# A change to a kernel

A Trainium2 kernel in Tile for eight cores. Each change is traced through the code before it is run; then its result is given, and at the end why.

## The inputs

From the reference program:

~~~python
D_MODEL = 1024
BATCH = 1
SEQ = 1024
DEPTH = 1
CTX_LEN = 256
GRID_W = 64
EPS = 1e-6
N_MOD = 6
A_WIDTH = D_MODEL
A_GROUPS = 8
A_GROUP_DIM = A_WIDTH // A_GROUPS
A_CHUNK = 128
B_HEADS = 4
B_DK = D_MODEL // 2 // B_HEADS
B_DV = D_MODEL // B_HEADS
B_QK_WIDTH = B_HEADS * B_DK
B_V_WIDTH = B_HEADS * B_DV
GATE_RANK = 16
GATE_TEMP = 16.0
GLA_CHUNK = 64
D_FF = ((8 * D_MODEL // 3 + 255) // 256) * 256
IN_SIZES = (A_WIDTH, A_WIDTH, B_QK_WIDTH, B_QK_WIDTH, B_V_WIDTH, B_V_WIDTH,
            GATE_RANK, GATE_RANK, D_MODEL, D_MODEL)
kernel_name = "hybrid_gmlp_gla_diffusion_block"
_first_inputs = setup_float32
_narrow_inputs = setup_float32
~~~

The reference program's inputs, by name, type and shape, before any split over the cores:

~~~text
x: bfloat16 [1, 1024, 1024]
c: bfloat16 [1, 1024]
ctx: bfloat16 [1, 256, 1024]
c_ctx: bfloat16 [1024]
w_ada: bfloat16 [1, 1024, 6144]
b_ada: bfloat16 [1, 6144]
norm1_g: bfloat16 [1, 1024]
w_in: bfloat16 [1, 1024, 7200]
ln_v_g: bfloat16 [1, 1024]
ln_v_b: bfloat16 [1, 1024]
w_spatial: bfloat16 [1, 8, 128, 128]
b_spatial: bfloat16 [1, 8, 128]
w_alpha_f: bfloat16 [1, 16, 512]
b_alpha_f: bfloat16 [1, 512]
w_alpha_b: bfloat16 [1, 16, 512]
b_alpha_b: bfloat16 [1, 512]
gla_norm_g: bfloat16 [1, 1024]
w_branch_a: bfloat16 [1, 1024, 1024]
w_branch_b: bfloat16 [1, 1024, 1024]
w_out: bfloat16 [1, 1024, 1024]
norm2_g: bfloat16 [1, 1024]
w_ffn_in: bfloat16 [1, 1024, 5632]
w_ffn_out: bfloat16 [1, 2816, 1024]
final_norm_g: bfloat16 [1024]
~~~

## The kernel

This version passes the check below. Parts that the changes do not touch are left out, as marked.

~~~python
from contextlib import ExitStack
from concourse import mybir
import concourse.bass as bass
BF = mybir.dt.bfloat16
F32 = mybir.dt.float32
AF = mybir.ActivationFunctionType
ALU = mybir.AluOpType
AX = mybir.AxisListType
ALL8 = ("core_a", "core_b", "hbm")
GROUPS = [list(range(8))]
EPS = 1e-6
# ... lines 12 to 18 stand in the diff
        "c": (None, ALL8),
        "c_ctx": (ALL8,),
        "w_ada": (None, ALL8, None),
        "ln_v_g": (None, ALL8),
# ... lines 23 to 32 stand in the diff
    nc = tc.nc
    pid = nc.sync.partition_id()
    with (
        tc.sbuf_pool(name="const", bufs=1) as cp,
        tc.sbuf_pool(name="rot", bufs=2) as rp,
        tc.sbuf_pool(name="shared", bufs=1) as hp,
        tc.tile_pool(name="psum", bufs=1, space=bass.MemoryType.PSUM) as pp,
# ... lines 40 to 42 left out
    ):
        wp = stack.enter_context(tc.sbuf_pool(name="phase1", bufs=1, reuse_waits="tile"))
        bp = stackb.enter_context(tc.sbuf_pool(name="phase1b", bufs=1, reuse_waits="tile"))
        def mm_ps(name="mm", dt=F32, shape=(128, 512)):
            return pp.tile(list(shape), dt, name=name, tag="mm", bufs=3)
        xt = cp.tile([128, 1024], BF, name="xt")
        ct = wp.tile([32, 1024], BF, name="ct", tag="qT")
        cc = cp.tile([128, 2], BF, name="cc")
        wada = bp.tile([128, 2048], BF, name="wada", tag="hck")
# ... lines 52 to 57 stand in the diff
        nc.sync.dma_start(out=cc[:, 0:1], in_=ins["c"][0].unsqueeze(1))
        nc.sync.dma_start(out=xt[:], in_=ins["x"][0])
        nc.scalar.dma_start(out=cc[:, 1:2], in_=ins["c_ctx"][:].unsqueeze(1))
# ... lines 61 to 66 stand in the diff
        winv = bp.tile([128, 8, 384], BF, name="winv")
        winq = bp.tile([128, 8, 640], BF, name="winq")
        wv = ins["w_in"][0].rearrange("(k p) f -> p k f", p=128)
        hd = (pid // 2) * 128
        ow = pid * 128
        nc.sync.dma_start(out=wina[:], in_=wv[:, :, 5120:5152])
        nc.sync.dma_start(out=winv[:, :, 128:256], in_=wv[:, :, bass.ds(ow + 3072, 128)])
# ... lines 74 to 82 stand in the diff
        wfi, wfo = [], []
        si = ins["w_ffn_in"][0].rearrange("(k p) (two f) -> p k two f", p=128, two=2)
        so = ins["w_ffn_out"][0].rearrange("(f p) c -> p f c", p=128)
        def load_wfi(pool, after=None):
            j = len(wfi)
            n = fsizes[j]
            t = pool.tile([128, 8, 2, n * 128], BF, name=f"wfi{j}", tag=f"wfi{j % 5}")
            if after is not None:
                nc.gpsimd.tensor_copy(t[0:1, 0, 0, 0:1], after)
            for two in range(2):
                for h in range(2):
                    nc.sync.dma_start(out=t[:, 4 * h:4 * h + 4, two, :],
                                      in_=si[:, 4 * h:4 * h + 4, two, 512 * j:512 * j + n * 128])
            wfi.append(t)
        def load_wfo():
            j = len(wfo)
            n = (8, 8, 6)[j]
            t = hp.tile([128, n, 1024], BF, name=f"wfo{j}", tag=("w_branch_a", "w_branch_b", "w_out")[j])
# ... lines 101 to 103 left out
        def gated_loads(after):
            nc.gpsimd.tensor_copy(winv[0:1, 0, 0:1], after)
            nc.sync.dma_start(out=winv[:, :, 0:128], in_=wv[:, :, bass.ds(ow + 1024, 128)])
            for at, col in ((0, hd + 2048), (256, ow + 4096), (128, ow), (384, ow + 5152), (512, ow + 6176)):
                nc.sync.dma_start(out=winq[:, :, at:at + 128], in_=wv[:, :, bass.ds(col, 128)])
            nc.sync.dma_start(out=wada2[:], in_=ins["w_ada"][0][:, 2048:6144])
            nc.sync.dma_start(out=vec[56:64, :], in_=ins["norm2_g"][0].rearrange("(a b) -> a b", b=128))
            nc.sync.dma_start(out=vec[74:75, :], in_=ins["gla_norm_g"][:, :])
# ... lines 112 to 127 stand in the diff
        msuf = cp.tile([128, 2, 128], BF, name="msuf")
        mtot = cp.tile([128, 3], BF, name="mtot")
        nhalf = cp.tile([128, 8], F32, name="nhalf")
        ssx = cp.tile([128, 2], F32, name="ssx")
        nc.vector.memset(nhalf[:], -0.5)
        nc.gpsimd.affine_select(out=ident[:], in_=ones[:], pattern=[[-1, 128]], compare_op=ALU.is_equal,
                                fill=0.0, base=0, channel_multiplier=1)
        nc.gpsimd.affine_select(out=masks[:, 0, :], in_=ones[:], pattern=[[1, 128]], compare_op=ALU.is_ge,
# ... lines 136 to 145 stand in the diff
        def rsq(out, in_, scale):
            n = in_.shape[1]
            v = cp.tile([128, 8], F32, name="rsq_v", bufs=2)
            y = cp.tile([128, 8], F32, name="rsq_y", bufs=2)
            a = cp.tile([128, 8], F32, name="rsq_a", bufs=2)
            v, y, a = v[:, 0:n], y[:, 0:n], a[:, 0:n]
            nc.vector.tensor_scalar(v, in_, scale, EPS, op0=ALU.mult, op1=ALU.add)
            nc.vector.tensor_scalar(y.bitcast(mybir.dt.int32), v.bitcast(mybir.dt.int32), -0.5, 1597463007.0,
                                    op0=ALU.mult, op1=ALU.add)
            nc.vector.tensor_scalar(v, v, -0.5, None, op0=ALU.mult)
            for it in range(3):
# ... lines 157 to 164 stand in the diff
        hlm = wp.tile([128, 1024], BF, name="hlm", tag="e3")
        hc = bp.tile([128, 8, 256], BF, name="hc")
# ... lines 167 to 179 stand in the diff
            nc.vector.scalar_tensor_tensor(scrc[:], ct[:], 1.0, ct[:], op0=ALU.mult, op1=ALU.mult,
                                           accum_out=ssx[0:32, 1:2])
            powm(rsx[:, 0:1], ssx[:, 0:1], 1.0 / 1024)
            nc.vector.tensor_scalar(thc[:], thc[:], 0.5, 0.5, op0=ALU.mult, op1=ALU.add)
# ... lines 184 to 187 left out
            psa = mm_ps()
# ... lines 189 to 191 left out
            n0 = cl.remote_dma_broadcast_einops(ada1g[:], ada1[:], remote_sem=cl.sems[0], repeat="R p f -> S p R f")
# ... lines 193 to 196 left out
            n2 = cl.remote_dma_broadcast_einops(hl[:, :, 0:512], hlm[:, 0:512], remote_sem=cl.sems[2],
                                                repeat="R p f -> S p R f")
# ... lines 199 to 203 left out
            n1 = cl.remote_dma_broadcast_einops(hc[:], hcm[:].rearrange("p k t -> p (k t)"), remote_sem=cl.sems[1],
                                                repeat="R p f -> S p R f")
            n3 = cl.remote_dma_broadcast_einops(hl[:, :, 512:1024], hlm[:, 512:1024], remote_sem=cl.sems[3],
                                                repeat="R p f -> S p R f")
            nc.vector.tensor_scalar(msuf[:], masks[:], -1.0, 1.0, op0=ALU.mult, op1=ALU.add)
            nc.vector.tensor_copy(mcum[:], masks[:])
            nc.vector.tensor_scalar(mcum[0:64, 0, :], masks[0:64, 0, :], 1.0, None, op0=ALU.subtract)
            nc.vector.tensor_scalar(mcum[64:128, 1, :], masks[64:128, 1, :], 1.0, None, op0=ALU.subtract)
            nc.vector.memset(mtot[:], 1.0)
            nc.vector.memset(mtot[64:128, 0:1], 0.0)
            nc.vector.memset(mtot[0:64, 2:3], 0.0)
            psv = pp.tile([128, 128], BF, name="psv", tag="mm", bufs=3)
# ... lines 216 to 266 stand in the diff
        qT = wp.tile([128, 1024], BF, name="qT", tag="qT")
        def zbank(b0):
            ps = pp.tile([128, 512], F32, name="z", tag="kk", bufs=2)
            for i in range(2):
                nc.tensor.matmul(ps[:, i * 256:(i + 1) * 256], afab[:, (b0 + i) * 128:(b0 + i + 1) * 128], walpha[:],
                                 start=True, stop=True)
            nc.scalar.activation(la[:, b0:b0 + 2, :, :].rearrange("p a b c -> p (a b c)"), ps[:], AF.Softplus, scale=-1.0)
        ps = mm_ps()
        for k in range(8):
            nc.tensor.matmul(ps[0:32, 0:256], wina[:, k, :], hck[:, k, :], start=(k == 0), stop=(k == 7))
        nc.vector.tensor_copy(afab[0:32, 0:256], ps[0:32, 0:256])
        ps = mm_ps()
        for b in range(2):
            for k in range(8):
# ... lines 281 to 294 stand in the diff
                for k in range(8):
                    nc.tensor.matmul(ps[:, r2 * 256:(r2 + 1) * 256], hl4[:, 2 * p + r2, k, :], winv[:, k, 0:256],
                                     start=(k == 0), stop=(k == 7))
# ... lines 298 to 304 stand in the diff
                nc.tensor.matmul(tot[:, d, b, :], la[:, b, d, :], mtot[:, d:d + 2], start=True, stop=True)
        ee = cp.tile([128, 2, N_BLK, 2], F32, name="ee")
        nc.scalar.activation(ee[:], tot[:], AF.Exp, scale=-1.0 / 16)
        kst = [wp.tile([128, N_BLK, 128], BF, name=f"kst{d}") for d in range(2)]
        kk = wp.tile([128, 8, 128], BF, name="kkt", tag="kkt")
        def k_state(b0, bn):
            for d in range(2):
                ps = mm_ps()
                o = ps[:, 0:bn * 128].rearrange("p (b c) -> p b c", b=bn)
                nc.tensor.matmul(o, msuf[:, d, :], la[:, b0:b0 + bn, d, :], start=True, stop=True)
                nc.scalar.activation(kst[d][:, b0:b0 + bn, :], o, AF.Exp, scale=-1.0 / 16)
# ... lines 316 to 329 stand in the diff
        order = [list(range(10)), [1, 0] + list(range(9, 1, -1))]
        def gla_step(s):
            ps = pp.tile([128, 2, 128], F32, name="kk", tag="kk", bufs=2)
            if s < 9:
                for d in range(2):
                    b = order[d][s]
                    nc.tensor.matmul(ps[:, d, :], kst[d][:, b, :], vnat(b), start=True, stop=True)
            for d in range(2):
                b = order[d][s]
                if s >= 2:
                    mid = ee[:, d, b, d:d + 1]
                    nc.scalar.activation(sall[d][:, b - 2, :], tprev[d][:], AF.Copy, scale=mid)
                if s == 9:
                    continue
                t = rp.tile([128, 128], F32, name=f"T{d}", bufs=3)
                if s == 0:
                    nc.vector.tensor_copy(t[:], ps[:, d, :])
                else:
                    nc.vector.scalar_tensor_tensor(t[:], tprev[d][:], ee[:, d, b, 1 - d:2 - d], ps[:, d, :],
                                                   op0=ALU.mult, op1=ALU.add)
                tprev[d] = t
        qdec = [wp.tile([128, 1024], BF, name=f"qdec{d}", tag=f"e{d}") for d in range(2)]
        kinv = [wp.tile([128, 1024], BF, name=f"kinv{d}", tag=f"e{2 + d}") for d in range(2)]
        def decays(g):
            sl = slice(g * 512, (g + 1) * 512)
            for d in range(2):
                ps = mm_ps()
                for b in range(4):
                    nc.tensor.matmul(ps[:, b * 128:(b + 1) * 128], la[:, 2 + 4 * g + b, d, :], mcum[:, d, :],
                                     start=True, stop=True)
                nc.scalar.activation(qdec[d][:, sl], ps[:], AF.Exp, scale=-1.0 / 16)
                nc.scalar.activation(kinv[d][:, sl], ps[:], AF.Exp, scale=1.0 / 16)
                nc.vector.tensor_tensor(kinv[d][:, sl], kinv[d][:, sl], kT[:, sl], ALU.mult)
        def proj_q(n):
            sl = slice(n * 512, (n + 1) * 512)
# ... lines 365 to 371 stand in the diff
        ada2g = cp.tile([128, 8, 32], F32, name="ada2g")
        wspT = cp.tile([128, 128], BF, name="wspT")
        A2A = "R P S F -> S P R F"
        def gla_att(d, g):
            ps = mm_ps()
            p3 = ps[:].rearrange("p (a b) -> p a b", a=4)
            h0, h1 = (slice(0, 64), slice(64, 128)) if d == 0 else (slice(64, 128), slice(0, 64))
            for b in range(4):
# ... lines 380 to 382 left out
                nc.tensor.matmul(p3[h0, b, h0], kb[:, h0], qb[:, h0], start=True, stop=True)
                nc.tensor.matmul(p3[:, b, h1], kb, qb[:, h1], start=True, stop=True)
            gl = slice(4 * g, 4 * g + 4)
            for hp_, hf in ((h0, h0), (slice(0, 128), h1)):
                nc.vector.tensor_tensor(attm[d][hp_, gl, hf], p3[hp_, :, hf],
# ... lines 388 to 411 stand in the diff
        uT, sr, th = late[:, 0, :], late[:, 1, :], late[:, 2, :]
        vln = late[:, 3, :].rearrange("p (r c) -> p r c", r=8)
        osq = th
        a2g = [wp.tile([128, 8, 128], BF, name=f"a2g{i}", tag=("kT", "la")[i]) for i in range(2)]
        a2a = wp.tile([128, 8, 128], BF, name="a2a", tag="qT")
        braw = wp.tile([128, 1024], BF, name="braw", tag="kkt")
        def proj_r(n):
            ps = proj(winq[:, :, 256:384], 128, n)
            sl = slice(n * 512, (n + 1) * 512)
            nc.scalar.activation(th[:, sl], ps, AF.Tanh, scale=0.5)
            nc.vector.scalar_tensor_tensor(sr[:, sl], th[:, sl], 1.0, ps, op0=ALU.add, op1=ALU.mult)
        def proj_u(n):
            nc.scalar.activation(uT[:, n * 512:(n + 1) * 512], proj(winq[:, :, 128:256], 128, n), AF.Gelu)
        def proj_g(gi, n):
            ps = proj(winq[:, :, 384 + gi * 128:512 + gi * 128], 128, n)
            tg = rp.tile([128, 512], BF, name="tg")
            nc.scalar.activation(tg[:], ps, AF.Tanh, scale=0.5)
            nc.vector.tensor_scalar(a2g[gi][:, 4 * n:4 * n + 4, :], tg[:].rearrange("p (r t) -> p r t", r=4),
                                    0.5, 0.5, op0=ALU.mult, op1=ALU.add)
        def gla_o(g):
# ... lines 432 to 446 left out
            nc.vector.scalar_tensor_tensor(braw[:, sl], po[:], vecT[:, 74:75], sr[:, sl], op0=ALU.mult, op1=ALU.mult)
        pst = pp.tile([128, 8, 128], BF, name="pst2", tag="tp", bufs=1)
        nc.tensor.transpose(pst[:, 0, :], vec[:], ident[:])
        nc.tensor.transpose(pst[:, 1, :], wsp[:], ident[:])
        nc.vector.tensor_copy(vecT[:, 56:76], pst[:, 0, 56:76])
        nc.vector.tensor_copy(wspT[:], pst[:, 1, :])
        nc.vector.tensor_scalar(vecT[:, 74:75], vecT[:, 74:75], 0.5, None, op0=ALU.mult)
        mv = cp.tile([128, 8, 2], F32, name="mv")
        rsv = cp.tile([128, 8], F32, name="rsv")
        proj_r(0)
# ... lines 457 to 476 stand in the diff
        ssd = cp.tile([128, 8, 1], F32, name="ssd")
        sso = cp.tile([128, 8], F32, name="sso")
        bT = hp.tile([128, 8, 128], BF, name="bT")
        am2 = cp.tile([128, 32], F32, name="am2")
# ... lines 481 to 487 stand in the diff
            return dg
        def gate_row(i, h, dg):
# ... lines 490 to 546 stand in the diff
        wp = p2
        yT = wp.tile([128, 8, 128], BF, name="yT")
        ty = wp.tile([128, 8, 128], BF, name="ty", tag="m1")
        def branch(w, src, gate, out, g):
            ps = mm_ps()
            for m in range(4):
                mc = slice((4 * g + m) * 128, (4 * g + m + 1) * 128)
                for k in range(8):
                    nc.tensor.matmul(ps[:, m * 128:(m + 1) * 128], w[:, k, mc], src[:, k, :],
# ... lines 556 to 576 stand in the diff
        def residual(out, ps, sl, gate, res, name):
            t = p2.tile([128, 512], F32, name="tres", bufs=2)
            w = sl.stop - sl.start
            nc.vector.tensor_tensor(t[:, 0:w], ps, gate[:, sl], ALU.mult)
            nc.vector.tensor_tensor(out[:, sl], t[:, 0:w], res[:, sl], ALU.add)
        for i, (c0, c1) in enumerate(((0, 512), (512, 768), (768, 1024))):
            sl = slice(c0, c1)
            po = pp.tile([128, 512], F32, name="po2", tag="o", bufs=2)
            for k in range(8):
# ... lines 586 to 591 stand in the diff
        xn2 = wp.tile([128, 1024], BF, name="xn2", tag="m1")
        nc.vector.tensor_scalar(xn2[:, 0:512], x1[:, 0:512], r2[:, 0:1], None, op0=ALU.mult)
        nc.scalar.activation(xn2[:, 512:1024], x1[:, 512:1024], AF.Copy, scale=r2[:, 0:1])
        h2 = wp.tile([128, 8, 128], BF, name="h2", tag="m0")
        pst = [pp.tile([128, 4, 128], BF, name=f"psh{i}", tag="mm", bufs=3) for i in range(2)]
        for k in range(8):
            nc.tensor.transpose(pst[k // 4][:, k % 4, :], xn2[:, k * 128:(k + 1) * 128], ident[:])
        for k in range(8):
            ps = pst[k // 4][:, k % 4, :]
            if k < 4:
                nc.vector.tensor_scalar(h2[:, k, :], ps, gs2[:, k:k + 1], am2[:, 8 + k:9 + k], op0=ALU.mult, op1=ALU.add)
            else:
                nc.scalar.activation(h2[:, k, :], ps, AF.Identity, scale=gs2[:, k:k + 1], bias=am2[:, 8 + k:9 + k])
        mid = wp.tile([128, 22, 128], BF, name="mid")
        for j in range(6):
            n = fsizes[j]
            pg = mm_ps()
            pa = pp.tile([128, 512], F32, name="pa", tag="o", bufs=2)
            for two, dst in ((1, pg), (0, pa)):
                for f in range(n):
                    for k in range(8):
# ... lines 613 to 620 stand in the diff
                load_wfo()
                nc.sync.dma_start(out=fgb[:], in_=ins["final_norm_g"][:].partition_broadcast(128))
            sg = p2.tile([128, 512], BF, name="sg", bufs=2)
            nc.scalar.activation(sg[:, 0:n * 128], pg[:, 0:n * 128], AF.Silu)
            nc.vector.tensor_tensor(mid[:, 4 * j:4 * j + n, :].rearrange("p a b -> p (a b)"), pa[:, 0:n * 128],
                                    sg[:, 0:n * 128], ALU.mult)
# ... lines 627 to 637 stand in the diff
                po = pp.tile([128, 512], F32, name="acc", tag="kk", bufs=2)
                for f in range(22):
                    nc.tensor.matmul(po[:, 0:c1 - c0], mid[:, f, :], wfo[f // 8][:, f % 8, sl],
                                     start=(f == 0), stop=(f == 21))
                residual(x2, po[:, 0:c1 - c0], sl, gb[1], x1, "b")
                nc.scalar.activation(scr2[:, 0:c1 - c0], x2[:, sl], AF.Square, accum_out=ss3[:, i:i + 1])
# ... lines 644 to 655 stand in the diff
                nc.scalar.activation(pall[:, r, :], pall[:, r, :], AF.Copy, scale=r3g[:, r, 0:1])
            else:
                nc.vector.tensor_scalar(pall[:, r, :], pall[:, r, :], r3g[:, r, 0:1], None, op0=ALU.mult)
            nc.sync.dma_start(out=ov[:, r, :], in_=pall[:, r, :])
~~~

## The check

Each version is built for the chip and then run in the instruction-level simulator with its race detector on. The run must end, and the outputs must be finite and agree with the reference within bounds. A version can fail by a data race, a semaphore race, a deadlock, NaN or inf, wrong values, a read of memory that it has not written, or a refusal by the build. The simulator fills memory that was never written with NaN and refuses most reads of bytes that still belong to an earlier tile. Tile gives a tile its slot at its first write; tiles of one tag take their slots in the order in which the code first writes them, while other ready work may be reordered; a deadlock over slots is found when the kernel is built.

## Change 1, to the kernel above

~~~diff
--- before.py
+++ after.py
@@ -12,7 +12,6 @@
 N_LAT = 8
 N_BLK = 10
 def input_shard_spec():
-    heads = ("core_a", "core_b")
     return {
         "x": (None, ALL8, None),
         "ctx": (None, ALL8, None),
@@ -23,10 +22,6 @@
         "ln_v_b": (None, ALL8),
         "w_spatial": (None, ALL8, None, None),
         "b_spatial": (None, ALL8, None),
-        "w_alpha_f": (None, None, heads),
-        "w_alpha_b": (None, None, heads),
-        "b_alpha_f": (None, heads),
-        "b_alpha_b": (None, heads),
         "gla_norm_g": (None, ALL8),
     }
 def kernel(tc, ins, outs):
@@ -52,6 +47,7 @@
         wada2 = wp.tile([128, 4096], BF, name="wada2", tag="t8")
         vec = cp.tile([128, 128], BF, name="vec")
         walpha = cp.tile([33, 256], BF, name="walpha")
+        walls = cp.tile([33, 4, 2, 128], BF, name="walls")
         ones = cp.tile([128, 128], BF, name="ones")
         warm = cp.tile([128, 1], BF, name="warm")
         nc.vector.memset(ones[:], 1.0)
@@ -61,6 +57,7 @@
         nc.scalar.dma_start(out=ct[:], in_=ins["ctx"][0])
         nc.sync.dma_start(out=wada[:], in_=ins["w_ada"][0][:, 0:2048])
         nc.scalar.activation(warm[:], ones[:, 0:1], AF.Tanh)
+        nc.vector.memset(walls[:], 0.0)
         nc.vector.memset(walpha[:], 0.0)
         nc.vector.memset(vec[:], 0.0)
         wina = bp.tile([128, 8, 32], BF, name="wina")
@@ -74,9 +71,12 @@
         nc.sync.dma_start(out=winv[:, :, 256:384], in_=wv[:, :, bass.ds(hd + 2560, 128)])
         nc.sync.dma_start(out=vec[0:8, :], in_=ins["norm1_g"][0].rearrange("(a b) -> a b", b=128))
         nc.sync.dma_start(out=vec[8:56, :], in_=ins["b_ada"][0].rearrange("(a b) -> a b", b=128))
+        for d, (w, b) in enumerate((("w_alpha_f", "b_alpha_f"), ("w_alpha_b", "b_alpha_b"))):
+            nc.sync.dma_start(out=walpha[16 * d:16 * d + 16, 128 * d:128 * d + 128], in_=ins[w][0][:, bass.ds(hd, 128)])
+            nc.sync.dma_start(out=walpha[32:33, 128 * d:128 * d + 128], in_=ins[b][:, bass.ds(hd, 128)])
         lngb = cp.tile([128, 2, 128], BF, name="lngb")
         wsp = cp.tile([128, 128], BF, name="wsp")
-        bsp = cp.tile([1, 4, 128], BF, name="bsp")
+        bsp = cp.tile([1, 128], BF, name="bsp")
         wbig = {}
         fgb = cp.tile([128, 1024], BF, name="fgb")
         fsizes = [4, 4, 4, 4, 4, 2]
@@ -112,16 +112,17 @@
             nc.sync.dma_start(out=lngb[:, 0, :], in_=ins["ln_v_g"][0].partition_broadcast(128))
             nc.sync.dma_start(out=lngb[:, 1, :], in_=ins["ln_v_b"][0].partition_broadcast(128))
             nc.sync.dma_start(out=wsp[:], in_=ins["w_spatial"][0, 0])
-            for i in range(4):
-                nc.sync.dma_start(out=bsp[:, i, :], in_=ins["b_spatial"][0])
-            for nm in ("w_branch_a", "w_branch_b", "w_out"):
+            nc.sync.dma_start(out=bsp[:], in_=ins["b_spatial"][0])
+            load_big("w_branch_a")
+            load_big("w_branch_b")
+        def load_big(nm, after=None):
                 t = hp.tile([128, 8, 1024], BF, name=nm, tag=nm)
                 src = ins[nm][0].rearrange("(k p) f -> p k f", p=128)
+                if after is not None:
+                    nc.gpsimd.tensor_copy(t[0:1, 0, 0:1], after)
                 for h in range(4):
                     nc.sync.dma_start(out=t[:, 2 * h:2 * h + 2, :], in_=src[:, 2 * h:2 * h + 2, :])
                 wbig[nm] = t
-            load_wfi(hp)
-            load_wfi(hp)
         ident = cp.tile([128, 128], BF, name="ident")
         masks = cp.tile([128, 2, 128], BF, name="masks")
         mcum = cp.tile([128, 2, 128], BF, name="mcum")
@@ -136,10 +137,9 @@
                                 fill=0.0, base=0, channel_multiplier=-1)
         nc.gpsimd.affine_select(out=masks[:, 1, :], in_=ones[:], pattern=[[-1, 128]], compare_op=ALU.is_ge,
                                 fill=0.0, base=0, channel_multiplier=1)
-        nc.gpsimd.dma_start(out=walpha[0:16, 0:128], in_=ins["w_alpha_f"][0])
-        nc.gpsimd.dma_start(out=walpha[16:32, 128:256], in_=ins["w_alpha_b"][0])
-        nc.gpsimd.dma_start(out=walpha[32:33, 0:128], in_=ins["b_alpha_f"][:, :])
-        nc.gpsimd.dma_start(out=walpha[32:33, 128:256], in_=ins["b_alpha_b"][:, :])
+        for d, (w, b) in enumerate((("w_alpha_f", "b_alpha_f"), ("w_alpha_b", "b_alpha_b"))):
+            nc.gpsimd.dma_start(out=walls[16 * d:16 * d + 16, :, d, :], in_=ins[w][0].rearrange("p (h c) -> p h c", h=4))
+            nc.gpsimd.dma_start(out=walls[32:33, :, d, :], in_=ins[b].rearrange("p (h c) -> p h c", h=4))
         def powm(out, in_, scale):
             nc.vector.tensor_scalar(out, in_, scale, EPS, op0=ALU.mult, op1=ALU.add)
             nc.gpsimd.tensor_tensor(out, out, nhalf[0:out.shape[0], 0:out.shape[1]], ALU.pow)
@@ -157,8 +157,7 @@
                 nc.vector.tensor_tensor(a, y, y, ALU.mult)
                 nc.vector.tensor_tensor(a, a, v, ALU.mult)
                 nc.vector.scalar_tensor_tensor(out if it == 2 else y, a, 1.5, y, op0=ALU.add, op1=ALU.mult)
-        afab = wp.tile([33, 1280], BF, name="afab", tag="afab")
-        attm = [wp.tile([128, 8, 128], BF, name=f"attm{d}") for d in range(2)]
+        afab = wp.tile([33, 384], BF, name="afab")
         ada1 = cp.tile([128, 32], F32, name="ada1")
         ada1g = cp.tile([128, 8, 32], F32, name="ada1g")
         hcm = cp.tile([128, 8, 32], BF, name="hcm")
@@ -167,13 +166,16 @@
         hl = bp.tile([128, 8, 1024], BF, name="hl")
         vecT = cp.tile([128, 128], F32, name="vecT")
         scr = wp.tile([128, 1024], BF, name="scr", tag="e0")
-        scrc = wp.tile([32, 1024], BF, name="scrc", tag="la")
+        scrc = wp.tile([32, 1024], BF, name="scrc", tag="kkt")
         xn = wp.tile([128, 1024], BF, name="xn", tag="e1")
         cn = wp.tile([32, 1024], BF, name="cn", tag="e2")
         rsx = cp.tile([128, 2], F32, name="rsx")
         sil = cp.tile([128, 2], BF, name="sil")
         thc = cp.tile([128, 2], F32, name="thc")
-        with tc.collective(replica_groups=GROUPS, shared_outs=[ada1g[:], hc[:], hl[:]], sems=4) as cl:
+        la = wp.tile([128, N_BLK, 2, 128], BF, name="la", tag="la")
+        lao = wp.tile([128, 4, 2, 256], BF, name="lao", tag="attm")
+        hom = wp.tile([128, 8, 128], BF, name="hom", tag="e1")
+        with tc.collective(replica_groups=GROUPS, shared_outs=[ada1g[:], hc[:], hl[:], la[:, 2:10]], sems=5) as cl:
             nc.vector.memset(afab[32:33, :], 1.0)
             nc.scalar.activation(scr[:], xt[:], AF.Square, accum_out=ssx[:, 0:1])
             nc.scalar.activation(thc[:], cc[:], AF.Tanh, scale=0.5)
@@ -216,51 +218,67 @@
             nc.tensor.transpose(psv[:, 0:64], vec[0:64, :], ident[0:64, 0:64])
             nc.vector.tensor_copy(vecT[:, 0:56], psv[:, 0:56])
             cl.wait_inc(cl.sems[0], n0, acquire=[ada1g[:]])
+            am = cp.tile([128, 16, 2], F32, name="am")
+            nc.vector.tensor_reduce(am[:].rearrange("p a b -> p (a b)"), ada1g[:].rearrange("p r f -> p f r"),
+                                    AX.X, ALU.add)
+            gs1 = cp.tile([128, 2, 8], F32, name="gs1")
+            sh1 = cp.tile([128, 2, 8], F32, name="sh1")
+            for v in range(2):
+                nc.vector.scalar_tensor_tensor(gs1[:, v, :], am[:, 8:16, v], 1.0, vecT[:, 16:24], op0=ALU.add, op1=ALU.add)
+                nc.vector.tensor_tensor(sh1[:, v, :], am[:, 0:8, v], vecT[:, 8:16], ALU.add)
+            for v in range(2):
+                nc.vector.tensor_tensor(gs1[:, v, :], gs1[:, v, :], vecT[:, 0:8], ALU.mult)
+            hl4 = hl[:].rearrange("p r (k t) -> p r k t", k=8)
+            gated_loads(gs1[0:1, 0, 0:1])
+            def shift_scale(eng, o, src, v, k):
+                if eng == 0:
+                    nc.vector.tensor_scalar(o, src, gs1[:, v, k:k + 1], sh1[:, v, k:k + 1], op0=ALU.mult, op1=ALU.add)
+                elif eng == 1:
+                    nc.scalar.activation(o, src, AF.Identity, scale=gs1[:, v, k:k + 1], bias=sh1[:, v, k:k + 1])
+                else:
+                    nc.gpsimd.tensor_scalar(o, src, gs1[:, v, k:k + 1], sh1[:, v, k:k + 1], op0=ALU.mult, op1=ALU.add)
+            def modulate(n, ks):
+                for k in ks:
+                    o = hl4[:, 4 * n:4 * n + 4, k, :]
+                    shift_scale((0, 0, 1, 2)[k % 4], o, o, 0, k)
+            for k in range(8):
+                shift_scale((0, 0, 1, 0, 0, 1, 0, 2)[k], hom[:, k, :], hlm[:, k * 128:(k + 1) * 128], 0, k)
+            ps = mm_ps()
+            for k in range(8):
+                nc.tensor.matmul(ps[0:32, 0:128], wina[:, k, :], hom[:, k, :], start=(k == 0), stop=(k == 7))
+            nc.vector.tensor_copy(afab[0:32, 256:384], ps[0:32, 0:128])
+            for hh in range(2):
+                ps = mm_ps()
+                nc.tensor.matmul(ps[:], afab[:, 256:384],
+                                 walls[:, 2 * hh:2 * hh + 2, :, :].rearrange("p a b c -> p (a b c)"), start=True, stop=True)
+                p3 = ps[:].rearrange("p (h c) -> p h c", h=2)
+                nc.scalar.activation(lao[:, 2 * hh:2 * hh + 2, 0, :], p3, AF.Softplus, scale=-1.0)
+                nc.vector.tensor_copy(lao[:, 2 * hh:2 * hh + 2, 1, :], lao[:, 2 * hh:2 * hh + 2, 0, :])
+            n4 = cl.remote_dma_broadcast_einops(la[:, 2:10].rearrange("p r d c -> p r (d c)"),
+                                                lao[:].rearrange("p h j c -> p (h j) c"), remote_sem=cl.sems[4],
+                                                rearrange="R P S F -> S P R F")
             cl.wait_inc(cl.sems[2], n2, acquire=[hl[:, :, 0:512]])
             cl.wait_inc(cl.sems[1], n1, acquire=[hc[:]])
             cl.wait_inc(cl.sems[3], n3, acquire=[hl[:, :, 512:1024]])
-        am = cp.tile([128, 16, 2], F32, name="am")
-        nc.vector.tensor_reduce(am[:].rearrange("p a b -> p (a b)"), ada1g[:].rearrange("p r f -> p f r"), AX.X, ALU.add)
-        gs1 = cp.tile([128, 2, 8], F32, name="gs1")
-        sh1 = cp.tile([128, 2, 8], F32, name="sh1")
-        for v in range(2):
-            nc.vector.tensor_tensor(sh1[:, v, :], am[:, 0:8, v], vecT[:, 8:16], ALU.add)
-            nc.vector.scalar_tensor_tensor(gs1[:, v, :], am[:, 8:16, v], 1.0, vecT[:, 16:24], op0=ALU.add, op1=ALU.add)
-            nc.vector.tensor_tensor(gs1[:, v, :], gs1[:, v, :], vecT[:, 0:8], ALU.mult)
-        hl4 = hl[:].rearrange("p r (k t) -> p r k t", k=8)
-        gated_loads(gs1[0:1, 0, 0:1])
-        def modulate(n, ks):
-            for k in ks:
-                o = hl4[:, 4 * n:4 * n + 4, k, :]
-                if k % 4 == 2:
-                    nc.scalar.activation(o, o, AF.Identity, scale=gs1[:, 0, k:k + 1], bias=sh1[:, 0, k:k + 1])
-                elif k % 4 == 3:
-                    nc.gpsimd.tensor_scalar(o, o, gs1[:, 0, k:k + 1], sh1[:, 0, k:k + 1], op0=ALU.mult, op1=ALU.add)
-                else:
-                    nc.vector.tensor_scalar(o, o, gs1[:, 0, k:k + 1], sh1[:, 0, k:k + 1], op0=ALU.mult, op1=ALU.add)
+            cl.wait_inc(cl.sems[4], n4, acquire=[la[:, 2:10]])
         modulate(0, range(4))
         modulate(1, range(4))
         hck = bp.tile([128, 8, 256], BF, name="hck", tag="hck")
         hcv = hc[:].rearrange("p r (k t) -> p k r t", k=8)
         for k in range(8):
-            o = hck[:, k, :].rearrange("p (r t) -> p r t", r=8)
-            if k in (2, 4, 6):
-                nc.scalar.activation(o, hcv[:, k], AF.Identity, scale=gs1[:, 1, k:k + 1], bias=sh1[:, 1, k:k + 1])
-            elif k == 7:
-                nc.gpsimd.tensor_scalar(o, hcv[:, k], gs1[:, 1, k:k + 1], sh1[:, 1, k:k + 1], op0=ALU.mult, op1=ALU.add)
-            else:
-                nc.vector.tensor_scalar(o, hcv[:, k], gs1[:, 1, k:k + 1], sh1[:, 1, k:k + 1], op0=ALU.mult, op1=ALU.add)
+            shift_scale((0, 0, 1, 0, 1, 0, 1, 2)[k], hck[:, k, :].rearrange("p (r t) -> p r t", r=8), hcv[:, k], 1, k)
         modulate(0, range(4, 8))
         modulate(1, range(4, 8))
+        attm2 = wp.tile([128, 2, 8, 128], BF, name="attm", tag="attm")
+        attm = [attm2[:, d] for d in range(2)]
         for d in range(2):
-            nc.gpsimd.memset(attm[d][:], 0.0)
+            nc.gpsimd.memset(attm[d], 0.0)
         def proj(w, m, n):
             ps = mm_ps()
             o3 = ps[0:m, :].rearrange("p (r t) -> p r t", r=4)
             for k in range(8):
                 nc.tensor.matmul(o3, w[:, k, :], hl4[:, 4 * n:4 * n + 4, k, :], start=(k == 0), stop=(k == 7))
             return ps[0:m, :]
-        la = wp.tile([128, N_BLK, 2, 128], BF, name="la", tag="la")
         vk = wp.tile([128, 2, 256], BF, name="vk")
         vt = wp.tile([128, 8, 256], BF, name="vt")
         kT = wp.tile([128, 1024], BF, name="kT", tag="kT")
@@ -281,14 +299,9 @@
                 nc.tensor.matmul(ps[:, b * 256:(b + 1) * 256], hck[:, k, b * 128:(b + 1) * 128], winv[:, k, 128:384],
                                  start=(k == 0), stop=(k == 7))
         nc.vector.tensor_copy(vk[:].rearrange("p a b -> p (a b)"), ps[:])
-        for n in range(2):
-            nc.vector.tensor_copy(afab[0:32, 256 + n * 512:768 + n * 512], proj(wina, 32, n))
-            if n == 0:
-                zbank(0)
-            ps = proj(winv[:, :, 256:384], 128, n)
-            nc.vector.tensor_copy(kT[:, n * 512:(n + 1) * 512], ps)
-            for i in range(2):
-                zbank(2 + 4 * n + 2 * i)
+        zbank(0)
+        def proj_k(n):
+            nc.vector.tensor_copy(kT[:, n * 512:(n + 1) * 512], proj(winv[:, :, 256:384], 128, n))
         def proj_v(p):
             ps = mm_ps()
             for r2 in range(2):
@@ -298,7 +311,8 @@
             nc.vector.tensor_copy(vt[:, 2 * p:2 * p + 2, :].rearrange("p a b -> p (a b)"), ps[:])
         def vnat(b):
             return vk[:, b, 0:128] if b < 2 else vt[:, b - 2, 128:256]
-        proj_v(0)
+        proj_k(0)
+        proj_k(1)
         tot = pp.tile([128, 2, N_BLK, 2], F32, name="tot", tag="tp", bufs=1)
         for d in range(2):
             for b in range(N_BLK):
@@ -316,14 +330,15 @@
                 src = vk[:, :, 128:256] if b0 == 0 else kk[:, b0 - 2:b0 - 2 + bn, :]
                 nc.vector.tensor_tensor(kst[d][:, b0:b0 + bn, :], kst[d][:, b0:b0 + bn, :], src, ALU.mult)
         k_state(0, 2)
-        proj_v(1)
+        proj_v(0)
         ps = pp.tile([128, 8, 128], BF, name="pst", tag="tp", bufs=1)
         for b in range(8):
             nc.tensor.transpose(ps[:, b, :], kT[:, b * 128:(b + 1) * 128], ident[:])
         nc.vector.tensor_copy(kk[:], ps[:])
         k_state(2, 4)
+        proj_v(1)
+        k_state(6, 4)
         proj_v(2)
-        k_state(6, 4)
         sall2 = bp.tile([128, 2, 8, 128], BF, name="sall", tag="hck")
         sall = [sall2[:, d] for d in range(2)]
         tprev = [None, None]
@@ -365,7 +380,7 @@
             nc.vector.tensor_scalar(qT[:, sl], proj(winq[:, :, 0:128], 128, n), 128.0 ** -0.5, None, op0=ALU.mult)
             for d in range(2):
                 nc.vector.tensor_tensor(qdec[d][:, sl], qdec[d][:, sl], qT[:, sl], ALU.mult)
-        gv = wp.tile([128, 8, 128], BF, name="gv", tag="afab")
+        gv = wp.tile([128, 8, 128], BF, name="gv")
         bst = cp.tile([128, 8, 6], F32, name="bst")
         bstg = cp.tile([128, 8, 48], F32, name="bstg")
         ada2 = cp.tile([128, 32], F32, name="ada2")
@@ -388,24 +403,27 @@
                                         masks[hp_, d:d + 1, hf].to_broadcast([hp_.stop - hp_.start, 4, 64]), ALU.mult)
         with tc.collective(replica_groups=GROUPS, shared_outs=[bstg[:], ada2g[:]], sems=2) as cl:
             gla_step(0)
-            decays(0)
             proj_v(3)
             gla_step(1)
+            decays(0)
+            proj_q(0)
             decays(1)
-            proj_q(0)
             gla_step(2)
             nc.scalar.activation(gv[:], vt[:, :, 0:128], AF.Gelu)
+            proj_q(1)
+            gla_step(3)
             psa = mm_ps()
             for m in range(32):
                 nc.tensor.matmul(psa[:, m:m + 1], wada2[:, m * 128:(m + 1) * 128], sil[:, 0:1], start=True, stop=True)
             nc.vector.tensor_copy(ada2[:], psa[:, 0:32])
-            n2 = cl.remote_dma_broadcast_einops(ada2g[:], ada2[:], remote_sem=cl.sems[1], repeat="R p f -> S p R f")
-            proj_q(1)
-            gla_step(3)
             for r in range(8):
                 nc.vector.bn_stats(bst[:, r, :], gv[:, r, :])
+            n2 = cl.remote_dma_broadcast_einops(ada2g[:], ada2[:], remote_sem=cl.sems[1], repeat="R p f -> S p R f")
             n = cl.remote_dma_broadcast_einops(bstg[:], bst[:].rearrange("p a b -> p (a b)"), remote_sem=cl.sems[0],
                                                repeat="R p f -> S p R f")
+            load_big("w_out", after=bst[0:1, 7, 0:1])
+            load_wfi(hp)
+            load_wfi(hp)
             cl.wait_inc(cl.sems[1], n2, acquire=[ada2g[:]])
             cl.wait_inc(cl.sems[0], n, acquire=[bstg[:]])
         late = wp.tile([128, 4, 1024], BF, name="late", tag="t8")
@@ -457,20 +475,23 @@
         gla_step(4)
         proj_r(1)
         gla_step(5)
+        proj_u(0)
+        gla_step(6)
         gla_att(0, 0)
         gla_att(1, 0)
-        gla_step(6)
-        proj_u(0)
+        proj_u(1)
+        gla_step(7)
         b4 = bstg[:].rearrange("p r (b s) -> p r b s", s=6)
         for r in range(8):
             nc.vector.bn_aggr(mv[:, r, :], b4[:, :, r, :])
-        gla_step(7)
+        rsq(rsv[:], mv[:, :, 1], 1.0)
         gla_att(0, 1)
         gla_att(1, 1)
         gla_step(8)
+        for r in range(8):
+            nc.vector.tensor_scalar(vln[:, r, :], gv[:, r, :], mv[:, r, 0:1], rsv[:, r:r + 1],
+                                    op0=ALU.subtract, op1=ALU.mult)
         gla_step(9)
-        rsq(rsv[:], mv[:, :, 1], 1.0)
-        proj_u(1)
         ad = hp.tile([128, 8, 128], BF, name="ad")
         bd = hp.tile([128, 8, 128], BF, name="bd")
         gd = [hp.tile([128, 8, 128], BF, name=f"gd{i}") for i in range(2)]
@@ -481,7 +502,7 @@
         gs2 = cp.tile([128, 8], F32, name="gs2")
         gb = [cp.tile([128, 1024], BF, name=f"gb{i}") for i in range(2)]
         def dgs(i, h):
-            dg = rp.tile([128, 4, 128], BF, name="dg")
+            dg = rp.tile([128, 4, 128], BF, name="dg", bufs=3)
             for m in range(4):
                 c = 24 * i + 4 * h + m
                 nc.vector.tensor_scalar(dg[:, m, :], ident[:], am2[:, c:c + 1], None, op0=ALU.mult)
@@ -490,57 +511,50 @@
             ps = mm_ps()
             nc.tensor.matmul(ps[:], ones[:], dg[:].rearrange("p a b -> p (a b)"), start=True, stop=True)
             nc.scalar.activation(gb[i][:, h * 512:(h + 1) * 512], ps[:], AF.Copy)
-        with tc.collective(replica_groups=GROUPS, shared_outs=[bd[:], ssd[:]], sems=2) as cl:
+        with tc.collective(replica_groups=GROUPS, shared_outs=[bd[:], ssd[:], ad[:], gd[0][:], gd[1][:]], sems=5) as cl:
+            proj_g(0, 0)
+            nc.vector.tensor_tensor(vln, vln, lngb[:, 0:1, :].to_broadcast([128, 8, 128]), ALU.mult)
+            nc.vector.tensor_tensor(vln, vln, lngb[:, 1:2, :].to_broadcast([128, 8, 128]), ALU.add)
             gla_o(0)
-            for r in range(8):
-                nc.vector.tensor_scalar(vln[:, r, :], gv[:, r, :], mv[:, r, 0:1], rsv[:, r:r + 1],
-                                        op0=ALU.subtract, op1=ALU.mult)
             gla_o(1)
-            proj_g(0, 0)
+            proj_g(0, 1)
             ps = mm_ps()
             for s in range(8):
                 nc.tensor.matmul(ps[:, s:s + 1], osq[:, s * 128:(s + 1) * 128], ones[:, 0:1], start=True, stop=True)
             nc.vector.tensor_copy(sso[:], ps[:, 0:8])
-            n = cl.remote_dma_broadcast_einops(ssd[:], sso[:].unsqueeze(2), remote_sem=cl.sems[0], rearrange=A2A)
-            n2 = cl.remote_dma_broadcast_einops(bd[:], braw[:].rearrange("p (s t) -> p s t", s=8),
+            ns = cl.remote_dma_broadcast_einops(ssd[:], sso[:].unsqueeze(2), remote_sem=cl.sems[0], rearrange=A2A)
+            nb = cl.remote_dma_broadcast_einops(bd[:], braw[:].rearrange("p (s t) -> p s t", s=8),
                                                 remote_sem=cl.sems[1], rearrange=A2A)
-            cl.wait_inc(cl.sems[0], n, acquire=[ssd[:]])
-            cl.wait_inc(cl.sems[1], n2, acquire=[bd[:]])
-        with tc.collective(replica_groups=GROUPS, shared_outs=[ad[:], gd[0][:], gd[1][:]], sems=3) as cl:
-            nc.vector.tensor_tensor(vln, vln, lngb[:, 0:1, :].to_broadcast([128, 8, 128]), ALU.mult)
-            nc.vector.tensor_tensor(vln, vln, lngb[:, 1:2, :].to_broadcast([128, 8, 128]), ALU.add)
-            proj_g(0, 1)
             for g in range(2):
                 ps = mm_ps()
-                nc.tensor.matmul(ps[:], ones[0:1, :], bsp[:].rearrange("p a b -> p (a b)"), start=True, stop=False,
+                nc.tensor.matmul(ps[:].rearrange("p (a b) -> p a b", a=4), ones[0:1, :],
+                                 bsp[:].unsqueeze(1).to_broadcast([1, 4, 128]), start=True, stop=False,
                                  skip_group_check=True)
                 for b in range(4):
                     nc.tensor.matmul(ps[:, b * 128:(b + 1) * 128], vln[:, 4 * g + b, :], wspT[:],
                                      start=False, stop=(b == 3), skip_group_check=True)
                 nc.vector.tensor_tensor(a2a[:, 4 * g:4 * g + 4, :], ps[:].rearrange("p (r t) -> p r t", r=4),
                                         uT[:, g * 512:(g + 1) * 512].rearrange("p (r t) -> p r t", r=4), ALU.mult)
-            na = cl.remote_dma_broadcast_einops(ad[:], a2a[:], remote_sem=cl.sems[0], rearrange=A2A)
-            ng0 = cl.remote_dma_broadcast_einops(gd[0][:], a2g[0][:], remote_sem=cl.sems[1], rearrange=A2A)
+            na = cl.remote_dma_broadcast_einops(ad[:], a2a[:], remote_sem=cl.sems[2], rearrange=A2A)
+            ng0 = cl.remote_dma_broadcast_einops(gd[0][:], a2g[0][:], remote_sem=cl.sems[3], rearrange=A2A)
+            proj_g(1, 0)
             nc.vector.tensor_reduce(am2[:], ada2g[:].rearrange("p r f -> p f r"), AX.X, ALU.add)
             nc.vector.tensor_tensor(am2[:], am2[:], vecT[:, 24:56], ALU.add)
             nc.vector.scalar_tensor_tensor(gs2[:], am2[:, 16:24], 1.0, vecT[:, 56:64], op0=ALU.add, op1=ALU.mult)
-            d0 = dgs(0, 0)
-            d1 = dgs(0, 1)
-            proj_g(1, 0)
-            gate_row(0, 0, d0)
-            gate_row(0, 1, d1)
             proj_g(1, 1)
-            ng1 = cl.remote_dma_broadcast_einops(gd[1][:], a2g[1][:], remote_sem=cl.sems[2], rearrange=A2A)
-            rso = cp.tile([128, 4], F32, name="rso")
-            s3 = ssd[:].rearrange("p (h two) o -> p h (two o)", two=2)
-            nc.vector.tensor_tensor(rso[:].unsqueeze(2), s3[:, :, 0:1], s3[:, :, 1:2], ALU.add)
-            rsq(rso[:], rso[:], 1.0 / 256)
-            diag = rp.tile([128, 4, 128], BF, name="dg")
-            for h in range(4):
-                nc.vector.tensor_scalar(diag[:, h, :], ident[:], rso[:, h:h + 1], None, op0=ALU.mult)
-            cl.wait_inc(cl.sems[0], na, acquire=[ad[:]])
-            cl.wait_inc(cl.sems[1], ng0, acquire=[gd[0][:]])
-            cl.wait_inc(cl.sems[2], ng1, acquire=[gd[1][:]])
+            ng1 = cl.remote_dma_broadcast_einops(gd[1][:], a2g[1][:], remote_sem=cl.sems[4], rearrange=A2A)
+            cl.wait_inc(cl.sems[0], ns, acquire=[ssd[:]])
+            cl.wait_inc(cl.sems[1], nb, acquire=[bd[:]])
+            cl.wait_inc(cl.sems[2], na, acquire=[ad[:]])
+            cl.wait_inc(cl.sems[3], ng0, acquire=[gd[0][:]])
+            cl.wait_inc(cl.sems[4], ng1, acquire=[gd[1][:]])
+        rso = cp.tile([128, 4], F32, name="rso")
+        s3 = ssd[:].rearrange("p (h two) o -> p h (two o)", two=2)
+        nc.vector.tensor_tensor(rso[:].unsqueeze(2), s3[:, :, 0:1], s3[:, :, 1:2], ALU.add)
+        rsq(rso[:], rso[:], 1.0 / 256)
+        diag = rp.tile([128, 4, 128], BF, name="dg", bufs=3)
+        for h in range(4):
+            nc.vector.tensor_scalar(diag[:, h, :], ident[:], rso[:, h:h + 1], None, op0=ALU.mult)
         stackb.close()
         stack.close()
         p2 = stack.enter_context(tc.sbuf_pool(name="phase2", bufs=1, reuse_waits="tile"))
@@ -556,21 +570,24 @@
                                      start=(k == 0), stop=(k == 7))
             gl = slice(4 * g, 4 * g + 4)
             nc.vector.tensor_tensor(out[:, gl, :], ps[:].rearrange("p (m t) -> p m t", m=4), gate[:, gl, :], ALU.mult)
-        load_wfi(p2, after=gd[1][0:1, 0, 0:1])
+        load_wfi(p2, after=a2g[1][0:1, 0, 0:1])
         load_wfi(p2)
         load_wfi(p2)
-        branch(wbig["w_branch_a"], ad, gd[0], yT, 0)
+        for g in range(2):
+            branch(wbig["w_branch_a"], ad, gd[0], yT, g)
         psr = mm_ps()
         nc.tensor.matmul(psr[:], ones[:], diag[:].rearrange("p a b -> p (a b)"), start=True, stop=True)
         nc.vector.tensor_tensor(bT[:].rearrange("p (h two) t -> p h two t", two=2),
                                 bd[:].rearrange("p (h two) t -> p h two t", two=2),
                                 psr[:].rearrange("p (h t) -> p h t", h=4).unsqueeze(2).to_broadcast([128, 4, 2, 128]),
                                 ALU.mult)
-        branch(wbig["w_branch_a"], ad, gd[0], yT, 1)
+        for h in range(2):
+            gate_row(0, h, dgs(0, h))
         for g in range(2):
             branch(wbig["w_branch_b"], bT, gd[1], ty, g)
             gl = slice(4 * g, 4 * g + 4)
             nc.vector.tensor_tensor(yT[:, gl, :], yT[:, gl, :], ty[:, gl, :], ALU.add)
+        dg2 = [dgs(1, h) for h in range(2)]
         x1 = wp.tile([128, 1024], F32, name="x1")
         scr2 = wp.tile([128, 512], BF, name="scr2")
         ss2 = cp.tile([128, 4], F32, name="ss2")
@@ -586,6 +603,8 @@
                 nc.tensor.matmul(po[:, 0:c1 - c0], yT[:, k, :], wbig["w_out"][:, k, sl], start=(k == 0), stop=(k == 7))
             residual(x1, po[:, 0:c1 - c0], sl, gb[0], xt, "a")
             nc.scalar.activation(scr2[:, 0:c1 - c0], x1[:, sl], AF.Square, accum_out=ss2[:, i:i + 1])
+        for h in range(2):
+            gate_row(1, h, dg2[h])
         r2 = cp.tile([128, 1], F32, name="r2")
         nc.vector.tensor_reduce(r2[:], ss2[:, 0:3], AX.X, ALU.add)
         powm(r2[:], r2[:], 1.0 / 1024)
@@ -613,8 +632,6 @@
                         nc.tensor.matmul(dst[:, f * 128:(f + 1) * 128], wfi[j][:, k, two, f * 128:(f + 1) * 128],
                                          h2[:, k, :], start=(k == 0), stop=(k == 7))
             if j == 0:
-                for h in range(2):
-                    gate_row(1, h, dgs(1, h))
                 load_wfi(hp)
                 load_wfo()
                 load_wfo()
@@ -627,11 +644,11 @@
         x2 = x1
         xo = wp.tile([128, 1024], BF, name="xo")
         ss3 = cp.tile([128, 4], F32, name="ss3")
-        parts = ((0, 512), (512, 896), (896, 1024))
+        parts = ((0, 384), (384, 640), (640, 896), (896, 1024))
         pall = p2.tile([128, 8, 1024], BF, name="pall", tag="wfi2")
         r3 = cp.tile([128, 1], F32, name="r3")
         r3g = cp.tile([128, 8, 1], F32, name="r3g")
-        with tc.collective(replica_groups=GROUPS, shared_outs=[pall[:], r3g[:]], sems=4) as cl:
+        with tc.collective(replica_groups=GROUPS, shared_outs=[pall[:], r3g[:]], sems=5) as cl:
             ns = []
             for i, (c0, c1) in enumerate(parts):
                 sl = slice(c0, c1)
@@ -644,12 +661,12 @@
                 nc.vector.tensor_tensor(xo[:, sl], x2[:, sl], fgb[:, sl], ALU.mult)
                 ns.append(cl.remote_dma_broadcast_einops(pall[:, :, sl], xo[:, sl], remote_sem=cl.sems[i],
                                                          repeat="R p f -> S p R f"))
-            nc.vector.tensor_reduce(r3[:], ss3[:, 0:3], AX.X, ALU.add)
+            nc.vector.tensor_reduce(r3[:], ss3[:, 0:4], AX.X, ALU.add)
             powm(r3[:], r3[:], 1.0 / 1024)
-            n = cl.remote_dma_broadcast_einops(r3g[:], r3[:], remote_sem=cl.sems[3], repeat="R p f -> S p R f")
+            n = cl.remote_dma_broadcast_einops(r3g[:], r3[:], remote_sem=cl.sems[4], repeat="R p f -> S p R f")
             for i, (c0, c1) in enumerate(parts):
                 cl.wait_inc(cl.sems[i], ns[i], acquire=[pall[:, :, c0:c1]])
-            cl.wait_inc(cl.sems[3], n, acquire=[r3g[:]])
+            cl.wait_inc(cl.sems[4], n, acquire=[r3g[:]])
         ov = outs[0][0].rearrange("(r p) f -> p r f", p=128)
         for r in range(8):
             if r in (2, 5):
~~~

### Trace

1. The diff in order.
 - Spec: the `heads` sharding goes, so every core holds the whole alpha weights and biases.
 - `walls` [33,4,2,128] is new; `walpha` is loaded on sync by head, `walls` on gpsimd. `bsp` becomes [1,128].
 - `load_big` is split out; `w_out`, wfi0 and wfi1 load later.
 - `afab` shrinks to 384 columns. `scrc` takes tag `kkt`, `hom` takes `e1`, `lao` takes `attm`; `la` moves ahead of the first collective, which gains `sems[4]`.
 - `am`, `gs1`, `sh1` and `gated_loads` move inside that collective; each core computes its own `la` block and sends it.
 - `proj_k`, `proj_v`, `decays` and `gla_step` are reordered; `attm2` is one tile; `gv` gets its own slot.
 - Two later collectives merge into one with five semaphores; `dg` has three buffers; gate rows move.
 - `load_wfi(p2, after=a2g[1]...)` replaces `gd[1]`.
 - The output goes in four parts, with five semaphores.

2. Alpha weights. `hd = (pid // 2) * 128` gives 0, 0, 128, ..., 384, inside `B_QK_WIDTH` = 512. `walpha[16*d:16*d+16, 128*d:...]` fills rows 0-15 and 16-31, and row 32 takes the biases, after `memset(walpha[:], 0.0)`. `walls[16*d:16*d+16, :, d, :]` takes 512 columns as 4 x 128. Off-diagonal parts stay zero from `memset(walls[:], 0.0)`. All 33 rows have a writer before the matmul.

3. Name `load_big`: it is defined after `gated_loads`, but `gated_loads` is called only in the collective, when the closure exists. `b_spatial[0]` is [1,128] on a core, which matches `bsp[:]`.

4. Own `la` block. `hlm` is k-major, like `hl4`; `hom[:, k, :]` takes columns k*128 to k*128+127 for k=0, 3 and 7, on Vector, Vector and GpSimd, all in SBUF. Do `gs1` and `sh1` exist? `cl.wait_inc(cl.sems[0], n0, acquire=[ada1g[:]])` precedes `am`, and `vecT[:, 0:56]` is written just above. The matmul fills `ps[0:32, 0:128]`, copied to `afab[0:32, 256:384]`; row 32 was set to 1.0. Each `hh` matmul has K=33 and 512 fp32 columns, one 2 KiB bank, as the Trainium skill's PSUM page allows. `hh`=0 writes heads 0-1 and `hh`=1 heads 2-3. All eight (h j) rows are written by the Softplus and the copy.

5. Does the exchange deliver the right head? Index S = 2h+j, so receiver 0 gets head 0, receiver 3 head 1 and receiver 7 head 3, equal to pid//2. Sender R lands in block R+2. The 256 columns are (d c) on both sides. `cl.wait_inc(cl.sems[4], n4, acquire=[la[:, 2:10]])` precedes `tot`, and `zbank(0)` writes blocks 0-1. All ten blocks have a writer.

6. Cross-core cycle in the first collective? `n4` needs only `ada1g`, whose sends come before any wait here. The waits on 2, 1 and 3 follow the `n4` send. `gated_loads` waits on `gs1`, hence on `n0` alone. No core needs a send that stands behind a wait for that core's own later work.

7. Slots by first write. `e1`: `xn`, `hom`, `qdec[1]`. `kkt`: `scrc`, `kk`, `braw`. `attm`: `lao`, `attm2`, both 4096 B; the memset waits for the accesses of `lao`. `la`: `la`, then `a2g[1]`, after `decays(1)`, the last reader of `la`. `t8`: `wada2`, then `late`; `psa` reads `wada2` before `proj_r(0)`. No tag needs a later tile before an earlier one is finished.

8. Reordered GLA. Steps 0 and 1 use blocks 0 and 1, from `vk`. Step 2 uses blocks 2 and 9; block 9 needs `proj_v(3)`, issued before `gla_step(1)`, and `k_state(6,4)` gives `kst` through block 9. `decays(0)` precedes `proj_q(0)` and `decays(1)` precedes `proj_q(1)`, so each `qdec` half is written before it is multiplied. `sall` slots 0-7 are filled by steps 2-9 before `gla_o(0)`. Closed.

9. Normalisation. `bn_aggr` precedes `rsq`, which precedes the eight `vln` writes, and both `lngb` passes precede the spatial matmuls. The bias moving operand repeats 128 elements with step zero over [1,4,128]: partition from dim 0, count 512, matching the output. Its `start=True` covers the bank, and the four following matmuls add.

10. Merged collective. `sems[0..4]` pair with `ns`, `nb`, `na`, `ng0` and `ng1`, one each; all five sends precede all five waits. `rso` reads `ssd` after its wait.

11. `dg`, three slots: `diag`, dg(0,0), dg(0,1), then dg(1,0) in `diag`'s slot once `psr` has read it, and dg(1,1) in dg(0,0)'s after its gate row. Consumers precede reuse. `gb[0]` is written before residual "a", `gb[1]` before residual "b".

12. The gate `a2g[1][0:1, 0, 0:1]` is read after `stack.close()`, and `a2g` came from `phase1`. Could wfi2 cover those bytes? With tags laid in order: `qT` 2048, `t8` 8192, `afab` 768, `e3`, `e0`, `kkt`, `e1` and `e2` at 2048 each put `la` at 21248. In `p2`, `yT` and `ty` take 4096 and wfi2 16384, ending at 20480, below it; wfi3 would cover it. The wfi3 DMAs follow the wfi2 DMAs on sync, and those wait for the copy's write. The bytes would therefore be intact at the read. Left-out lines could shift these offsets, and the Trainium skill does not say whether a closed pool's tile may be read. This place stays the open risk.

13. `w_out` first fills its tag after `bst`; wfo2 follows as the later tile. wfi0 and wfi1 use `hp`, wfi2-4 use `p2`, and wfi5 reuses wfi0 after j=0. Closed.

14. Output parts 384+256+256+128 = 1024; `ss3[:, 0:4]` has four writers; `sems[4]` carries `r3`. Indices agree.

15. Space: `walls` 2048, `dg` +1024, `afab`/`gv` +256, `bsp` -768, about 2.5 KiB; a total cannot be formed.

16. Forecast: no certain fault was found. The riskiest new access in the data path is the remote write of `la`, closed by the `sems[4]` wait before `tot`. The late read of `a2g[1]` is the possible fault, at the build or as a slot conflict, and on the layout above its bytes are still whole.

Verdict before the run: it passes the check (chance of passing: 60 in 100).

### Result

The version deadlocked.

~~~text
concourse.bass_interp.DeadlockException: Deadlock detected!
Core 0, ins I-1039, BassTilePoolBoundary (release boundary of pool phase1) from kernel.py::559 deadlocked waiting for instruction I-1046, InstTensorCopy from kernel.py::91 to complete in instruction I-1039
Core 0, ins I-1039, BassTilePoolBoundary (release boundary of pool phase1) from kernel.py::559 deadlocked waiting for instruction I-1976, BassTileRelease from test.py::541 to start in instruction I-1039
Core 0, ins I-1040, BassTilePoolBoundary (alloc boundary of pool phase2) from kernel.py::560 deadlocked waiting for instruction I-1039, BassTilePoolBoundary (release boundary of pool phase1) from kernel.py::559 to start in instruction I-1040
Core 0, ins I-1046, InstTensorCopy from kernel.py::91 deadlocked waiting for instruction I-1040, BassTilePoolBoundary (alloc boundary of pool phase2) from kernel.py::560 to complete in instruction I-1046
Core 0, ins I-1047, InstDMACopy from kernel.py::94 deadlocked waiting for instruction I-1046, InstTensorCopy from kernel.py::91 to complete in instruction I-1047
Core 0, ins I-1047, InstDMACopy from kernel.py::94 deadlocked waiting for instruction I-1040, BassTilePoolBoundary (alloc boundary of pool phase2) from kernel.py::560 to complete in instruction I-1047
Core 0, ins I-1048, InstDMACopy from kernel.py::94 deadlocked waiting for instruction I-1040, BassTilePoolBoundary (alloc boundary of pool phase2) from kernel.py::560 to complete in instruction I-1048
Core 0, ins I-1048, InstDMACopy from kernel.py::94 deadlocked waiting for instruction I-1047, InstDMACopy from kernel.py::94 to start in instruction I-1048
Core 0, ins I-1049, InstDMACopy from kernel.py::94 deadlocked waitin
~~~

## Trying a fix

Step 12 came upon this read and left it open as a risk to the bytes; the message makes it a cycle. Release boundary I-1039 of phase1 waits for I-1046, the InstTensorCopy of `load_wfi` reading `a2g[1]`, which waits for alloc boundary I-1040 of phase2, which waits for I-1039.

~~~diff
--- before.py
+++ after.py
@@ -571,5 +571,5 @@
             gl = slice(4 * g, 4 * g + 4)
             nc.vector.tensor_tensor(out[:, gl, :], ps[:].rearrange("p (m t) -> p m t", m=4), gate[:, gl, :], ALU.mult)
-        load_wfi(p2, after=a2g[1][0:1, 0, 0:1])
+        load_wfi(p2, after=gd[1][0:1, 0, 0:1])
         load_wfi(p2)
         load_wfi(p2)
~~~

`gd[1]` lives in `hp`, which stays open, so the gate copy no longer holds the release of phase1 while it waits for phase2. No bytes are added. The copy now waits for the `sems[4]` count, whose send precedes it on every core, so no cycle arises across cores. The deadlock may have hidden a race or a wrong value in the merged collective or the `la` exchange, which stays the main doubt. Chance of passing: 77 in 100.

The patched version passed the check.

The pass confirms that reading `gd[1]` breaks the cycle; the patched version was not run on a chip. The patch cures the fault. It takes back one line of the change: the wfi2 load is again ordered after the count from all the cores that guards `gd[1]` (`sems[4]` here, `sems[2]` before the change), not after this core's own `a2g[1]`. The rest of the change stays, and no other printed `p2` load is gated on a `phase1` tile.

## Why change 1 failed

In Tile a tile's release depends on all its accessors, and the release of a pool stands behind those of its tiles. A reader of a `phase1` tile must therefore finish before `phase1` is released. `a2g` comes from `wp.tile` while `wp` is still `phase1`, but its late reader writes a `p2` tile. Before the change the gate was `gd[1]`, an `hp` tile, whose pool is still open there, so no reader of `phase1` depended on `phase2`.

On a chip. The build stops while the instructions are being ordered, so no program exists and nothing reaches a chip.

The trace in hindsight. Step 12 found the line and asked the wrong question: "Could wfi2 cover those bytes?" It worked out offsets from a layout that the code does not print in full, and kept the place only as an open risk. What it needed was printed: `wp.tile` makes `a2g`, `stack.close()` comes before `p2`, and the copy's output is a `p2` tile. The order is impossible whatever the offsets. Its closing remark on the skill was no answer, since the rule on releases decides.

Step 6 argues from waits placed after a send, as if a wait held the core. By default `wait_inc` holds no engine, and later accesses of the acquired buffers wait. Its conclusion survives, and the patched version passed with that exchange unchanged. Step 16 ranked this place only as possible, although the cycle is certain on every schedule.

To carry over. When a change moves a gate or another access past a pool's close, or gives a gate there a new source, check which pool each tile came from. If the new pool's alloc boundary waits for the closed pool's release, as here, one instruction that accesses tiles of both pools closes a cycle: the release waits for the instruction, and the instruction waits for the alloc boundary.
